# A change to a kernel

A Trainium2 kernel in raw Bass. Each change is traced through the code before it is run; then its result is given, and at the end why.

## The inputs

From the reference program:

~~~python
D_MODEL = 1024
BATCH = 1
SEQ = 256
DEPTH = 2
PLE_DIM = 256
FOX_HEADS = 8
FOX_HEAD_DIM = 64
FOX_WIDTH = FOX_HEADS * FOX_HEAD_DIM
Q_BLOCK = 128
POOL_WINDOWS = (2, 4, 8, 16)
POOL_GROUPS = 4
POOL_GROUP_DIM = 128
POOL_WIDTH = POOL_GROUPS * POOL_GROUP_DIM
GDN_HEADS = 4
GDN_HEAD_DIM = 128
GDN_WIDTH = GDN_HEADS * GDN_HEAD_DIM
GDN_CONV = 4
GDN_CHUNK = 64
N_BRANCHES = 3
IN_SPLITS = (3 * FOX_WIDTH, FOX_HEADS, POOL_WIDTH, 3 * GDN_WIDTH, GDN_HEADS, GDN_HEADS, GDN_WIDTH, N_BRANCHES * D_MODEL)
IN_WIDTH = sum(IN_SPLITS)
PEER_HEADS = 8
PEER_KEYS = 128
PEER_N_EXPERTS = PEER_KEYS * PEER_KEYS
PEER_QUERY_DIM = 256
PEER_HALF = PEER_QUERY_DIM // 2
PEER_TOPK = 16
PEER_TOKEN_BLOCK = 128
DEEPNORM_ALPHA = (2 * DEPTH) ** 0.25
DEEPNORM_BETA = (8 * DEPTH) ** -0.25
LN_EPS = 1e-5
RMS_EPS = 1e-6
L2_EPS = 1e-6
kernel_name = "hybrid_fox_pool_gdn_peer_deepnorm"
_drawn_inputs = setup_inputs
def setup_inputs(seed: int = 0) -> dict:
    key = jax.random.key(seed)
    ks = jax.random.split(key, 26)
    f32 = jnp.float32
    nrm = lambda k, shape, s: jax.random.normal(k, shape, f32) * s
    dt = jnp.exp(jax.random.uniform(ks[9], (DEPTH, GDN_HEADS), f32, math.log(1e-3), math.log(1e-1)))
    return {
        "x": nrm(ks[0], (BATCH, SEQ, D_MODEL), 1.0),
        "p": nrm(ks[1], (DEPTH, BATCH, SEQ, PLE_DIM), 1.0),
        "w_in": nrm(ks[2], (DEPTH, D_MODEL, IN_WIDTH), D_MODEL ** -0.5),
        "fox_fb": 3.0 + nrm(ks[3], (DEPTH, FOX_HEADS), 0.5),
        "pool_w": nrm(ks[4], (DEPTH, POOL_GROUPS, POOL_GROUP_DIM, POOL_GROUP_DIM), POOL_GROUP_DIM ** -0.5),
        "pool_scale": 1.0 + nrm(ks[5], (DEPTH, POOL_WIDTH), 0.1),
        "gdn_conv": nrm(ks[6], (DEPTH, GDN_CONV, 1, 3 * GDN_WIDTH), GDN_CONV ** -0.5),
        "gdn_a_log": jnp.log(jax.random.uniform(ks[7], (DEPTH, GDN_HEADS), f32, 1.0, 16.0)),
        "gdn_dt_bias": dt + jnp.log(-jnp.expm1(-dt)),
        "gdn_norm": 1.0 + nrm(ks[8], (DEPTH, GDN_HEAD_DIM), 0.05),
        "w_branch": nrm(ks[10], (DEPTH, N_BRANCHES, FOX_WIDTH, D_MODEL), FOX_WIDTH ** -0.5),
        "w_out": nrm(ks[11], (DEPTH, D_MODEL, D_MODEL), D_MODEL ** -0.5 * DEEPNORM_BETA),
        "ln1_g": 1.0 + nrm(ks[12], (DEPTH, D_MODEL), 0.05),
        "ln1_b": nrm(ks[13], (DEPTH, D_MODEL), 0.02),
        "peer_wq": nrm(ks[14], (DEPTH, D_MODEL, PEER_HEADS * PEER_QUERY_DIM), D_MODEL ** -0.5),
        "peer_k1": nrm(ks[15], (DEPTH, PEER_HEADS, PEER_KEYS, PEER_HALF), PEER_HALF ** -0.5),
        "peer_k2": nrm(ks[16], (DEPTH, PEER_HEADS, PEER_KEYS, PEER_HALF), PEER_HALF ** -0.5),
        "peer_u": nrm(ks[17], (DEPTH, PEER_N_EXPERTS, D_MODEL), D_MODEL ** -0.5),
        "peer_v": nrm(ks[18], (DEPTH, PEER_N_EXPERTS, D_MODEL), DEEPNORM_BETA),
        "ple_gate": nrm(ks[19], (DEPTH, D_MODEL, D_MODEL), D_MODEL ** -0.5),
        "ple_proj": nrm(ks[20], (DEPTH, PLE_DIM, D_MODEL), PLE_DIM ** -0.5 * DEEPNORM_BETA),
        "ln2_g": 1.0 + nrm(ks[21], (DEPTH, D_MODEL), 0.05),
        "ln2_b": nrm(ks[22], (DEPTH, D_MODEL), 0.02),
    }
def setup_inputs(seed=0):
    import zlib
    import numpy as np
    out = dict(_drawn_inputs(seed))
    spreads = {}
    factors = {}
    for name, (base, spread) in spreads.items():
        noise = np.random.default_rng([zlib.crc32(name.encode()), seed]).standard_normal(out[name].shape)
        drawn = base * np.exp(spread * noise) if base else spread * noise
        out[name] = __import__('jax').numpy.asarray(drawn.astype(out[name].dtype))
    for name, factor in factors.items():
        out[name] = (out[name] * factor).astype(out[name].dtype)
    return out
~~~

## The kernel

This version passes the check below. Parts that the changes do not touch are left out, as marked.

~~~python
from contextlib import ExitStack
import numpy as np
import concourse.bass as bass
from concourse import mybir
F32 = mybir.dt.float32
F32R = mybir.dt.float32r
U32 = mybir.dt.uint32
ALU = mybir.AluOpType
ACT = mybir.ActivationFunctionType
AX_X = mybir.AxisListType.X
P = 128
D = 1024
KT = D // P
T = 256
NB = T // P
DEPTH = 2
PLE = 256
FH, FD = 8, 64
GH, GD = 4, 128
CHUNK = 64
WINDOWS = (2, 4, 8, 16)
CONV = 4
BW = 512
EH, KEYS, TOPK = 8, 128, 16
NE = KEYS * KEYS
ALPHA = (2 * DEPTH) ** 0.25
LN_EPS, RMS_EPS, L2_EPS = 1e-5, 1e-6, 1e-6
MASKED = -1e30
LEVELS = 6
CAND_RUNS = ((0, 1, 16), (1, 1, 8), (2, 1, 5), (3, 1, 4), (4, 1, 3), (5, 3, 2), (8, 8, 1))
NCAND = sum(n * w for _, n, w in CAND_RUNS)
PIECE = 1024
RAWS, HIS = 7, 6
C_ID, C_TRI, C_ONES, C_BTRI, C_AFTER, C_ZERO, C_CMASK, C_DMASK = (i * P for i in range(8))
C_LEV = 8 * P
C_BAND = C_LEV + LEVELS * P
C_IOTA = C_BAND + 3 * 4 * P
C_SIGN = C_IOTA + 64
NCONST = C_SIGN + 16
Q_CONV, Q_PSC, Q_NORM = 0, 48, 52
Q_BIAS, Q_ALOG = 56, 72
Q_WS = 80
Q_PW = Q_WS + KT * 16
Q_PT = Q_PW + 512
NPARAM = Q_PT + 2 * T
RING = 8
RANKS = EH * TOPK
AHEAD = 2
SELECT_LINKS = 20
ROW_LINKS = TOPK
def steps():
    s = [("hT", b, q) for b in range(2) for q in range(2)]
    s += [("smallT",), ("pool", 0), ("pool", 1), ("small", 0), ("small", 1), ("softplus",)]
    s += [("gdn", 0, 0), ("gdn", 0, 1), ("cum", 0), ("cum", 1)]
    s += [("gdn", 1, 0), ("gdn", 1, 1), ("gbc", 0), ("gbc", 1)]
    s += [("gdn", 2, 0), ("gdn", 2, 1), ("pooled", 0), ("pooled", 1), ("z", 0), ("z", 1)]
    s += [("poolmix", 0), ("poolmix", 1)]
    s += [("tr", 0, 0), ("tr", 1, 0), ("tr", 2, 0), ("fq", 0), ("fq", 1)]
    s += [("t4", k, 0) for k in range(4)]
    s += [("tr", 0, 1), ("tr", 1, 1), ("tr", 2, 1), ("fk", 0), ("fk", 1)]
    s += [("t4", k, 1) for k in range(4)]
    s += [("lt", 0), ("at", 0), ("lt", 1), ("at", 1), ("fv", 0), ("fv", 1), ("t0", 0), ("t0", 1)]
    fox = []
    for b in range(2):
        for hp in range(4):
            fox.append(("fs", b, hp))
            if hp:
                fox += [("pt", b, hp - 1), ("fo", b, hp - 1)]
        fox += [("pt", b, 3), ("fo", b, 3), ("foT", b)]
    def gate(n):
        return [[("gate", n, c, b) for b in range(2)] for c in range(2)]
    def br(n):
        return [[("br", n, c, b) for b in range(2)] for c in range(2)]
    chain = []
    for lev in range(1, LEVELS):
        chain.append([("y", b, lev) for b in range(2)])
        chain.append([(k, b, lev) for b in range(2) for k in (("ty", "uy") if lev < LEVELS - 1 else ("uy",))])
    chain.append([("wT", 0), ("wT", 1)])
    for b in range(2):
        for c in range(2):
            chain.append([("vn", b, c)])
            chain.append([("o", b, c)] + ([("dS", b, c)] if (b, c) != (1, 1) else []))
        chain.append([("onorm", b)])
    fill = [fox[i:i + 3] for i in range(0, len(fox), 3)] + gate(0) + gate(1) + br(0) + [[]] + br(1) + gate(2)[:1] + [[]] + gate(2)[1:]
    tail = [("oT", 0), ("oT", 1)]
    for i in range(max(len(chain), len(fill))):
        s += chain[i] if i < len(chain) else []
        s += fill[i] if i < len(fill) else []
    s += tail
    s += sum(br(2), [])
    s += [("mT", b, q) for b in range(2) for q in range(2)]
    s += [("out", 0, 0), ("out", 0, 1), ("out", 1, 0), ("ln1", 0), ("out", 1, 1), ("ln1", 1)]
    s += [("pp", 0, 0), ("pp", 1, 0), ("h1T", 0, 0), ("h1T", 0, 1), ("pp", 0, 1), ("h1T", 1, 0), ("h1T", 1, 1), ("pp", 1, 1)]
    s += [("wq", u, p) for u in range(2) for p in range(2)] + [("sc", b, g) for g in range(2) for b in range(2)]
    s += [("select", 0), ("texp", 0), ("wq", 2, 0), ("wq", 2, 1), ("wq", 3, 0), ("wq", 3, 1)]
    s += [("sc", b, g) for g in range(2, 4) for b in range(2)]
    s += [("pg", 0, 0), ("pg", 0, 1), ("select", 1), ("texp", 1), ("pg", 1, 0), ("pg", 1, 1)]
    s += [("experts", 0), ("ln2", 0), ("experts", 1), ("ln2", 1)]
    return s
NO_BANK = {"softplus", "onorm", "ln1", "ln2", "select", "texp", "experts"}
STEPS = steps()
FILLS = [s for s in STEPS if s[0] not in NO_BANK]
NBANK = 6
def group_list():
    g = []
    for kind in ("pool", "gdn0", "gdn1", "gdn2", "z", "fq", "fk", "fv"):
        if kind in ("fq", "fk"):
# ... lines 108 to 113 left out
    for kind, n in (("gate", 0), ("gate", 1), ("br", 0), ("br", 1), ("gate", 2), ("br", 2)):
# ... lines 115 to 126 left out
GROUPS = group_list()
GROUP_OF = {step: i for i, g in enumerate(GROUPS) for step in g[0]}
PIECES = [(i, j) for i, g in enumerate(GROUPS) for j in range(len(g[2]))]
SPLIT_PIECES = [(i, j) for i, j in PIECES if GROUPS[i][1]]
COUNTED = [(i, j) for i, j in PIECES if GROUPS[i][2][j] is None]
def splits():
    order = [i for i, g in enumerate(GROUPS) if g[1]]
    at = {GROUPS[a][0][0]: b for a, b in zip(order, order[1:])}
    at["out", 1, 1] = at.pop(("out", 1, 0))
    return at
def lo_splits():
    order = [i for i, g in enumerate(GROUPS) if g[1]]
    at = {}
    for a, b in zip(order, order[1:]):
        st = GROUPS[a][0]
        early, late = st[0], st[len(st) // 2]
        if st[0] == ("out", 1, 0):
            early = late = ("out", 1, 1)
        at.setdefault(early, []).extend([(b, 0), (b, 1)])
        at.setdefault(late, []).extend([(b, 2), (b, 3)])
    return at
SPLIT_AT = splits()
LO_SPLIT_AT = lo_splits()
def build(nc, x, weights, params, lnrows, consts, experts, out):
    with ExitStack() as ctx:
        def sb(name, cols, dt=F32):
            return ctx.enter_context(nc.sbuf_tensor(name, [P, cols], dt))
        def sem(name):
            return ctx.enter_context(nc.semaphore(name))
        cst = sb("cst", NCONST)
# ... lines 157 to 159 left out
        def two_ways(name, cols):
            with nc.sbuf_tensor(name + "_r", [P, cols], F32R) as rounded:
                pass
            return sb(name, cols), rounded
# ... lines 164 to 170 left out
        arena, arena_r = two_ways("arena", 25612)
        def at(off, n):
            return arena[:, off:off + n]
# ... lines 174 to 177 left out
        fq = at(1024, 1024).rearrange("p (k t) -> p k t", k=4)
        fk = at(2048, 1024).rearrange("p (k t) -> p k t", k=4)
        fv = at(3072, 1024).rearrange("p (b n) -> p b n", b=2)
        fE = at(4096, 1024).rearrange("p (i j k) -> p i j k", i=2, j=2)
        fP = at(5120, 1024).rearrange("p (i n) -> p i n", i=2)
        fo = at(6144, 512)
        sq = at(6656, 512)
        cT = at(7168, 12 * 256).rearrange("p (k t) -> p k t", k=12)
        cin = at(10240, 4 * 259).rearrange("p (k t) -> p k t", k=4)
        lt, att, Um = (at(7168 + 1024 * i, 1024).rearrange("p (b n) -> p b n", b=2) for i in range(3))
        vnew = at(10240, 1024).rearrange("p (b n) -> p b n", b=2)
# ... lines 189 to 198 left out
        DT = at(20492, 1024).rearrange("p (b n) -> p b n", b=2)
# ... lines 200 to 220 left out
        wst, dots, gel, gw = sb("wst", 16), sb("dots", 16), sb("gel", 16), sb("gw", 16)
        tsum, trec = sb("tsum", 1), sb("trec", 1)
        smallT = at(6656, T)
        sm = sb("sm", 32)[:, :].rearrange("p (b n) -> p b n", b=2)
        spy, spe, spu, spl, spz, spd = (sb(f"sp{i}", 24)[:, :].rearrange("p (b n) -> p b n", b=2) for i in range(6))
        logs = sb("logs", 24)[:, :].rearrange("p (b n) -> p b n", b=2)
        spb, beta = sb("spb", 8)[:, :].rearrange("p (b n) -> p b n", b=2), sb("beta", 8)[:, :].rearrange("p (b n) -> p b n", b=2)
        aexp = sb("aexp", 4)
        cneg = sb("cneg", 24)[:, :].rearrange("p (b n) -> p b n", b=2)
# ... lines 230 to 233 left out
        fmax, fsum, frs = (sb(n, 16)[:, :].rearrange("p (b n) -> p b n", b=2) for n in ("fmax", "fsum", "frs"))
        oss, ors = (sb(n, 8)[:, :].rearrange("p (b n) -> p b n", b=2) for n in ("oss", "ors"))
        bst, mv, rstd = sb("bst", 12), sb("mv", 2), sb("rstd", 1)
        psum = ctx.enter_context(nc.psum_tensor("psum", [P, NBANK, 512], F32))
        acc = ctx.enter_context(nc.psum_tensor("acc", [P, D], F32))
        ident = cst[:, C_ID:C_ID + P]
        tri = cst[:, C_TRI:C_TRI + P]
        tri_ones = cst[:, C_TRI:C_TRI + 2 * P]
        ones = cst[:, C_ONES:C_ONES + P]
        btri = cst[:, C_BTRI:C_BTRI + P]
        after = cst[:, C_AFTER:C_AFTER + P]
        zero = cst[:, C_ZERO:C_ZERO + P]
        fmask = cst[:, C_ZERO:C_ZERO + 2 * P]
        dmask = cst[:, C_DMASK:C_DMASK + P]
        def lev(i):
            return cst[:, C_LEV + i * P:C_LEV + (i + 1) * P]
        def band(kind, g):
            return cst[:, C_BAND + (4 * kind + g) * P:][:, 0:P]
        def heads(ap, n=GH):
            return ap.rearrange("p (h d) -> p h d", h=n)
        def over(ap, n):
            return ap.unsqueeze(2).broadcast_to([ap.shape[0], ap.shape[1], n])
        def each(ap, n):
            return ap.unsqueeze(1).broadcast_to([ap.shape[0], n, ap.shape[1]])
        ident_in, consts_in, out_sent = sem("ident_in"), sem("consts_in"), sem("out_sent")
# ... lines 259 to 263 left out
        act_hi_ready, small_hi_ready, small_lo_ready = (sem(n) for n in ("act_hi_ready", "small_hi_ready", "small_lo_ready"))
        bank_filled = [sem(f"bank_filled{i}") for i in range(NBANK)]
        bank_drained = [sem(f"bank_drained{i}") for i in range(NBANK)]
        dve_step, act_step, pe_step = sem("dve_step"), sem("act_step"), sem("pe_step")
        sp_neg, sp_exp, sp_one, sp_ln, logs_ready = (sem(n) for n in ("sp_neg", "sp_exp", "sp_one", "sp_ln", "logs_ready"))
        ecum_ready, dt_ready, conv_ready, silu_ready = (sem(n) for n in ("ecum_ready", "dt_ready", "conv_ready", "silu_ready"))
        sq_ready, ss_ready, rs_ready = (sem(n) for n in ("sq_ready", "ss_ready", "rs_ready"))
        u_init, x1_ready, x_ready = (sem(n) for n in ("u_init", "x1_ready", "x_ready"))
        fmax_ready, fexp_ready = sem("fmax_ready"), sem("fexp_ready")
        oss_ready, ors_ready, on_ready = (sem(n) for n in ("oss_ready", "ors_ready", "on_ready"))
        merged_ready, var_ready, rstd_ready = (sem(n) for n in ("merged_ready", "var_ready", "rstd_ready"))
        h1_ready, h2_ready = sem("h1_ready"), sem("h2_ready")
        top_ready, texp_ready, idx_ready = (sem(n) for n in ("top_ready", "texp_ready", "idx_ready"))
# ... lines 277 to 280 left out
        def place(L, step):
            n = L * len(FILLS) + FILLS.index(step)
            return n % NBANK, n // NBANK
        def bank(L, step):
            return psum[:, place(L, step)[0], :]
        def filled(L, step):
            b, use = place(L, step)
            return bank_filled[b], use + 1
        def drained(L, step):
            b, use = place(L, step)
            return bank_drained[b], use + 1
        def loaded(L, piece):
            n = L * len(PIECES) + PIECES.index(piece)
            return piece_in[n % RAWS], 16 * (n // RAWS + 1)
        def used(L, piece):
            step = GROUPS[piece[0]][2][piece[1]]
            if step is None:
                return piece_used, L * len(COUNTED) + COUNTED.index(piece) + 1
            return filled(L, step)
        def raw_slot(L, piece):
            return (L * len(PIECES) + PIECES.index(piece)) % RAWS
        def split_number(L, piece):
            return L * len(SPLIT_PIECES) + SPLIT_PIECES.index(piece)
        def lo_ready(L, piece):
            return w_lo_ready, split_number(L, piece) + 1
        def split_at(L, step):
            if step not in SPLIT_AT:
                return []
            g = SPLIT_AT[step]
            return [(L, (g, j)) for j in range(len(GROUPS[g][2]))]
        def first_group(L):
            return [(L, (0, j)) for j in range(len(GROUPS[0][2]))] if L < DEPTH else []
        HI_STEPS = [st for st in FILLS if st[0] in ("hT", "h1T", "mT", "poolmix", "foT", "oT")]
        def hi_count(L, step):
            return L * len(HI_STEPS) + HI_STEPS.index(step) + 1
        def split_target(step):
            kind = step[0]
            if kind in ("hT", "h1T", "mT"):
                _, b, q = step
                return [hT[:, i, 4 * q:4 * q + 4, b * P:(b + 1) * P] for i in range(2)]
            if kind == "poolmix":
                return [brT[:, 0, i, 2 * step[1]:2 * step[1] + 2, :] for i in range(2)]
            b = step[1]
            return [brT[:, 1 if kind == "foT" else 0, i, :, b * P:(b + 1) * P] for i in range(2)]
        block = ctx.enter_context(nc.Block())
        @block.sync
        def _(sp):
            sp.dma_start(cst[:, C_ID:C_ID + P], consts[:, C_ID:C_ID + P]).then_inc(ident_in, 16)
            for b in range(NB):
                sp.dma_start(h[:, b, :], x[b * P:(b + 1) * P, :]).then_inc(x_in[b], 16)
            stream = [(L, piece) for L in range(DEPTH) for piece in PIECES]
            for n, (L, piece) in enumerate(stream):
                if n >= RAWS:
                    sp.wait_ge(*used(*stream[n - RAWS]))
                if n == 4:
                    sp.dma_start(cst[:, C_ID + P:], consts[:, C_ID + P:]).then_inc(consts_in, 16)
                sp.dma_start(raw[:, n % RAWS, :], weights[L * len(PIECES) + PIECES.index(piece)]).then_inc(piece_in[n % RAWS], 16)
            for b in range(NB):
                sp.wait_ge(h2_ready, (DEPTH - 1) * NB + b + 1)
                sp.dma_start(out[b * P:(b + 1) * P, :], h[:, b, :]).then_inc(out_sent, 16)
            sp.wait_ge(out_sent, 16 * NB)
        @block.gpsimd
        def _(pool):
            pool.dma_start(par[:, :], params[0]).then_inc(params_in, 16)
            pool.dma_start(lnr[:, :], lnrows[0, 0]).then_inc(ln_in, 16)
            pool.sem_inc(row_used, RING)
            for L in range(DEPTH):
                for step in STEPS:
                    kind = step[0]
                    if step == ("hT", 0, 0):
                        pool.wait_ge(small_hi_ready, L + 1)
                        nc.gpsimd.tensor_tensor(w_small[:, 1, :], par[:, Q_WS:Q_WS + KT * 16], w_small[:, 0, :].bitcast(F32), ALU.subtract).then_inc(small_lo_ready, 1)
                        if L == 0:
                            pool.wait_ge(consts_in, 16)
                    if kind == "y" and step[2] < LEVELS - 1:
                        _, b, l = step
                        pool.wait_ge(*filled(L, step))
                        nc.gpsimd.tensor_tensor(heads(Xm[:, b, :]), heads(lt[:, b, :]), each(lev(l + 1), GH), ALU.mult).then_inc(x_ready, 1)
                    if step == ("select", 0):
                        pool.wait_ge(h1_ready, NB * (L + 1))
                        pool.dma_start(lnr[:, :], lnrows[L, 1]).then_inc(ln_in, 16)
                    if kind == "experts":
                        b = step[1]
                        n0 = (L * NB + b) * RANKS
                        pool.wait_ge(*filled(L, ("sc", 1, 3)))
                        with pool.Fori(0, EH) as r:
                            for i in range(TOPK):
                                pool.wait_ge(row_used, r * TOPK + (n0 + i + 1))
                                pool.nop(nofuse=True)
                                if i == 0:
                                    pool.wait_ge(idx_ready, r + ((L * NB + b) * EH + 1))
                                    pool.nop(nofuse=True)
                                if b == 0 and i == RING - 2:
                                    pool.wait_ge(*filled(L, ("pg", 1, 1)))
                                if i % RING == 0:
                                    nc.gpsimd.tensor_copy(stage[:, i:i + RING], idxu[:, bass.ds(r * TOPK + (b * RANKS + i), RING)]).then_inc(idx_staged, 1)
                                    pool.wait_ge(idx_staged, r * 2 + ((L * NB + b) * 2 * EH + i // RING + 1))
                                    pool.nop(nofuse=True)
                                nc.gpsimd.indirect_dma_start(
                                    slots[i % RING][:, :], None, experts[:, :],
                                    bass.IndirectOffsetOnAxis(stage[:, i:i + 1], 0)).then_inc(slot_in[i % RING], 16)
                        if b == 0 and L + 1 < DEPTH:
                            pool.wait_ge(*filled(L, ("pp", 1, 1)))
                            pool.dma_start(par[:, :], params[L + 1]).then_inc(params_in, 16)
                    if kind == "ln2" and step[1] == 1 and L + 1 < DEPTH:
                        pool.wait_ge(h2_ready, NB * (L + 1))
                        pool.dma_start(lnr[:, :], lnrows[L + 1, 0]).then_inc(ln_in, 16)
        @block.tensor
        def _(pe):
            mm, tp = nc.tensor.matmul, nc.tensor.transpose
            links = [0]
            pe.wait_ge(ident_in, 16)
            def split(L, g, j):
                n = split_number(L, (g, j))
                pe.wait_ge(*lo_ready(L, (g, j)))
                return w_hi[:, n % HIS, :], w_lo[:, raw_slot(L, (g, j)), :]
            def whole(L, g, j):
                pe.wait_ge(*loaded(L, (g, j)))
                return raw[:, raw_slot(L, (g, j)), :]
            def read(L, g, j, last):
                if GROUPS[g][2][j] is None:
                    last.then_inc(piece_used, 1)
            def mm3(dst, left, right, start, stop):
                mm(dst, left[0], right[0], start=start, stop=False)
                mm(dst, left[0], right[1], start=False, stop=False)
                return mm(dst, left[1], right[0], start=False, stop=stop)
            def token_major(L, g, pieces, src, blocks, kt, uses):
                for j in pieces:
                    w = split(L, g, j)
                    for ps, b in blocks:
                        for i in range(2):
                            k = 2 * (j - pieces[0]) + i
                            last = mm3(ps, [src[:, i2, k, b * P:(b + 1) * P] for i2 in range(2)], [x[:, i * 512:(i + 1) * 512] for x in w], k == 0, k == kt - 1)
                        if j == pieces[-1]:
                            ends[b] = last
                    if uses and j != pieces[-1]:
                        read(L, g, j, last)
            def feature_major(L, g, ps, p):
                for i in range(2):
                    w = split(L, g, 2 * p + i)
                    for k in range(KT):
                        last = mm3(ps[:, i * T:(i + 1) * T], [x[:, k * P:(k + 1) * P] for x in w], [hT[:, i2, k, :] for i2 in range(2)], k == 0, k == KT - 1)
                    if i == 0:
                        read(L, g, 2 * p, last)
                return last
            ends = [None, None]
            for L in range(DEPTH):
                for step in FILLS + [("experts", 0), ("experts", 1)]:
                    kind = step[0]
                    if kind == "experts":
# ... lines 431 to 434 left out
                        for c in range(2):
                            mm(acc[:, c * 512:(c + 1) * 512], zero, cst[:, 0:512], start=True, stop=False)
                        def weigh(r, i, ends):
                            pe.wait_ge(diag_ready, r * TOPK + (n0 + i + 2))
                            pe.nop(nofuse=True)
                            for c in range(2):
                                last = mm(acc[:, c * 512:(c + 1) * 512], diag[:, i % 4, :], slots[i % RING][:, D + c * 512:D + (c + 1) * 512], start=False, stop=ends)
                            last.then_inc(acc_filled if ends else row_used, 1)
                        with pe.Fori(0, EH - 1) as r:
                            for i in range(TOPK):
# ... lines 445 to 449 left out
                        continue
                    bk, use = place(L, step)
                    ps = psum[:, bk, :]
                    both = kind in ("pool", "z", "fv", "gate", "br", "pg") or kind == "out" and step[1] == 0
                    blocks = [(ps, step[-1])]
                    if both and step[-1]:
                        ends[1].then_inc(bank_filled[bk], 1)
                        continue
                    if use:
# ... lines 459 to 501 left out
                        mm(ps[:, 0:8], tri, logs[:, b, 0:8], start=not b, stop=True)
                        mm(ps[:, 8:12], btri, logs[:, b, 8:12], start=True, stop=True)
                        last = mm(ps[:, 12:16], after, logs[:, b, 8:12], start=True, stop=True)
                    elif kind == "gbc":
                        b = step[1]
                        for hd in range(GH):
                            last = mm(ps[:, hd * P:(hd + 1) * P], logs[:, b, 8 + hd:9 + hd].broadcast_to([P, P]), btri, start=True, stop=True)
                    elif kind == "pooled":
                        pe.wait_ge(*drained(L, ("pool", 1)))
                        for i in range(2):
                            g = 2 * step[1] + i
# ... lines 513 to 603 left out
                        for hd in range(GH):
                            last = tp(ps[:, hd * P:(hd + 1) * P], om[:, b, hd * P:(hd + 1) * P], ident)
                    elif kind == "fs":
                        _, b, hp = step
                        if hp == 0:
                            pe.wait_ge(*drained(L, ("fq", 1)))
                            pe.wait_ge(*drained(L, ("fk", 1)))
                        width = (b + 1) * P
                        for j in range(2):
                            hd = 2 * hp + j
                            rows = slice(j * FD, (j + 1) * FD)
                            if j:
                                links[0] += 1
                                last.then_inc(pe_step, 1)
                                pe.wait_ge(pe_step, links[0])
                            mm(ps[:, j * T:j * T + width], fq[rows, hp, b * P:(b + 1) * P], fk[rows, hp, 0:width], start=True, stop=False)
                            last = mm(ps[:, j * T:j * T + width], logs[:, 0, hd:hd + 1].broadcast_to([P, P]), tri_ones[:, 0:width], start=False, stop=b == 0)
                            if b:
                                last = mm(ps[:, j * T + P:(j + 1) * T], logs[:, 1, hd:hd + 1].broadcast_to([P, P]), tri, start=False, stop=True)
                    elif kind == "pt":
                        _, b, hp = step
                        pe.wait_ge(fexp_ready, 2 * (L * 8 + b * 4 + hp + 1))
# ... lines 626 to 629 left out
                    elif kind == "fo":
                        _, b, hp = step
                        pe.wait_ge(*drained(L, ("pt", b, hp)))
                        pe.wait_ge(*drained(L, ("fv", 1)))
                        for j in range(2):
                            hd = 2 * hp + j
# ... lines 636 to 679 left out
        def _(act):
            AC = nc.scalar.activation
            links = [0]
            def link(ins, r=None):
                links[0] += 1
                ins.then_inc(act_step, 1)
                act.wait_ge(act_step, links[0] if r is None else r * ROW_LINKS + links[0])
                if r is not None:
                    act.nop(nofuse=True)
            def inv_sqrt(dst, src, tmp, ready):
                link(AC(tmp, src, ACT.Ln))
                AC(dst, tmp, ACT.Exp, scale=-0.5).then_inc(ready, 1)
            def split_hi(L, piece):
                n = split_number(L, piece)
                act.wait_ge(*loaded(L, piece))
                if n >= HIS:
                    m = n - HIS
                    act.wait_ge(*used(m // len(SPLIT_PIECES), SPLIT_PIECES[m % len(SPLIT_PIECES)]))
                AC(w_hi[:, n % HIS, :], raw[:, raw_slot(L, piece), :], ACT.Copy).then_inc(w_hi_ready, 1)
            act.sem_inc(dot_used, TOPK)
            for L in range(DEPTH):
                for step in STEPS:
# ... lines 702 to 790 left out
                    if kind == "tr":
                        _, k3, b = step
                        if k3 < 2:
                            n = L * 4 + b * 2 + k3 + 1
                            act.wait_ge(*filled(L, step))
                            if n > 1:
                                act.wait_ge(ss_ready, n - 1)
                            AC(sq, ps, ACT.Square).then_inc(sq_ready, 1)
                            act.wait_ge(ss_ready, n)
                            inv_sqrt(rsq[:, b, 4 * k3:4 * k3 + 4], ssq[:, b, 4 * k3:4 * k3 + 4], ssq[:, b, 4 * k3:4 * k3 + 4], rs_ready)
                        continue
                    if kind == "fs":
                        _, b, hp = step
                        act.wait_ge(fmax_ready, L * 8 + b * 4 + hp + 1)
                        for j in range(2):
                            hd = 2 * hp + j
                            e = fE[:, hp % 2, j, 0:(b + 1) * P]
                            AC(e, e, ACT.Exp, bias=fmax[:, b, hd:hd + 1], accum_out=fsum[:, b, hd:hd + 1]).then_inc(fexp_ready, 1)
                        continue
                    if kind == "fo":
                        continue
                    act.wait_ge(*filled(L, step))
                    if step in HI_STEPS:
                        hi, _ = split_target(step)
# ... lines 815 to 822 left out
                        continue
                    elif kind == "smallT":
                        last = AC(smallT[0:16, :], ps[0:16, 0:T], ACT.Copy)
                    elif kind == "pool":
                        last = AC(poolx[:, step[1], :], ps, ACT.Copy)
                    elif kind == "gdn":
                        _, u, p = step
# ... lines 830 to 881 left out
        def _(dve):
            TT, TS, STT, CP = nc.vector.tensor_tensor, nc.vector.tensor_scalar, nc.vector.scalar_tensor_tensor, nc.vector.tensor_copy
            links = [0]
            def link(ins, r=None):
                links[0] += 1
                ins.then_inc(dve_step, 1)
                dve.wait_ge(dve_step, links[0] if r is None else r * SELECT_LINKS + links[0])
                if r is not None:
                    dve.nop(nofuse=True)
# ... lines 891 to 960 left out
            def layer_norm(r, b, n, ready):
                for _ in norm(r, b, n, ready):
                    pass
            def split_lo(L, piece):
                n, s = split_number(L, piece), raw_slot(L, piece)
                dve.wait_ge(w_hi_ready, n + 1)
                TT(w_lo[:, s, :], raw[:, s, :], w_hi[:, n % HIS, :].bitcast(F32), ALU.subtract).then_inc(w_lo_ready, 1)
            dve.sem_inc(diag_ready, 1)
            for L in range(DEPTH):
                for step in STEPS:
# ... lines 971 to 1157 left out
                    elif kind in ("ty", "uy"):
                        b = step[1]
                        m = Tm if kind == "ty" else Um
                        dve.wait_ge(*filled(L, step))
                        TT(m[:, b, :], m[:, b, :], ps, ALU.add).then_inc(done, 1)
                    elif kind == "dS":
                        _, b, c = step
                        n = 2 * b + c
                        dve.wait_ge(*filled(L, step))
                        if n == 0:
                            last = CP(Sm[:, 1, :], ps)
                        else:
                            for hd in range(GH):
                                cs = slice(hd * P, (hd + 1) * P)
                                last = STT(Sm[:, (n + 1) % 2, cs], Sm[:, n % 2, cs], egl[:, b, 2 * hd + c:2 * hd + c + 1], ps[:, cs], ALU.mult, ALU.add)
                        last.then_inc(done, 1)
                    elif kind == "fs":
                        _, b, hp = step
                        w = (b + 1) * P
                        dve.wait_ge(*filled(L, step))
                        if hp >= 2:
                            dve.wait_ge(*filled(L, ("pt", b, hp - 2)))
                        elif b:
                            dve.wait_ge(*filled(L, ("pt", 0, hp + 2)))
                        for j in range(2):
                            hd = 2 * hp + j
                            last = STT(fE[:, hp % 2, j, 0:w], ps[:, j * T:j * T + w], cneg[:, b, hd:hd + 1], fmask[:, T - w:T], ALU.add, ALU.add)
                        last.then_inc(done, 1)
                        dve.wait_ge(*drained(L, step))
                        nc.vector.tensor_reduce(fmax[:, b, 2 * hp:2 * hp + 2], fE[:, hp % 2, :, 0:w], AX_X, ALU.max, negate=True).then_inc(fmax_ready, 1)
                    elif kind == "fo":
                        _, b, hp = step
                        dve.wait_ge(fexp_ready, 2 * (L * 8 + b * 4 + hp + 1))
                        link(nc.vector.reciprocal(frs[:, b, 2 * hp:2 * hp + 2], fsum[:, b, 2 * hp:2 * hp + 2]))
                        if b and hp == 0:
                            dve.wait_ge(*filled(L, ("foT", 0)))
                        dve.wait_ge(*filled(L, step))
                        TT(fo[:, hp * P:(hp + 1) * P].rearrange("p (j d) -> p j d", j=2), ps[:, 0:P].rearrange("p (j d) -> p j d", j=2), over(frs[:, b, 2 * hp:2 * hp + 2], FD), ALU.mult).then_inc(done, 1)
                    elif kind == "br":
                        _, n, c, b = step
                        cs = slice(c * 512, (c + 1) * 512)
                        g = gates[:, n % 2, b, c * 512:(c + 1) * 512]
                        dve.wait_ge(*filled(L, step))
                        dve.wait_ge(*drained(L, ("gate", n, c, b)))
                        if n == 0:
                            TT(merged[:, b, cs], ps, g, ALU.mult).then_inc(done, 1)
# ... lines 1204 to 1225 left out
def constants():
    c = np.zeros((P, NCONST), np.float32)
    r, t = np.arange(P)[:, None], np.arange(P)[None, :]
    same = r // CHUNK == t // CHUNK
    c[:, C_ID:C_ID + P] = r == t
    c[:, C_TRI:C_TRI + P] = r <= t
    c[:, C_ONES:C_ONES + P] = 1
    c[:, C_BTRI:C_BTRI + P] = (r <= t) & same
    c[:, C_AFTER:C_AFTER + P] = (r > t) & same
    c[:, C_CMASK:C_CMASK + P] = np.where(t <= r, 0, MASKED)
    c[:, C_DMASK:C_DMASK + P] = np.where((t >= r) & same, 0, MASKED)
    for i in range(LEVELS):
        s = 1 << i
        c[:, C_LEV + i * P:C_LEV + (i + 1) * P] = -1.0 * ((r // (2 * s) == t // (2 * s)) & (t // s % 2 == 1) & (r // s % 2 == 0))
    for g, w in enumerate(WINDOWS):
        for kind, (rb, tb) in enumerate(((0, 0), (0, 1), (1, 1))):
            rr, tt = r + rb * P, t + tb * P
            inside = (rr <= tt) & (rr > tt - w)
            c[:, C_BAND + (4 * kind + g) * P:][:, :P] = np.where(inside, 1.0 / np.minimum(tt + 1, w), 0) - (rr == tt)
    c[:, C_IOTA:C_IOTA + 64] = np.arange(64)
    c[:, C_SIGN:C_SIGN + 8] = -1
    c[:, C_SIGN + 8:C_SIGN + 12] = 1
    return c
def k_tiles(w):
    k, n = w.shape
    return w.reshape(k // P, P, n).transpose(1, 0, 2).reshape(P, -1)
def kernel(x, p, w_in, fox_fb, pool_w, pool_scale, gdn_conv, gdn_a_log, gdn_dt_bias, gdn_norm, w_branch, w_out,
# ... lines 1253 to 1269 left out
    params = np.zeros((DEPTH, P, NPARAM), np.float32)
    lnrows = np.empty((DEPTH, 2, P, 2 * D), np.float32)
    for L in range(DEPTH):
        def put(step, w, by_tile=False):
            g = GROUP_OF[step]
            n = L * len(PIECES) + PIECES.index((g, 0))
            for j in range(len(GROUPS[g][2])):
                pieces[n + j] = k_tiles(w[:, j * P:(j + 1) * P]) if by_tile else k_tiles(w[j * 2 * P:(j + 1) * 2 * P])
        w = w_in[L]
        for step, start in zip((("pool", 0), ("gdn", 0, 0), ("gdn", 1, 0), ("gdn", 2, 0), ("z", 0), ("fq", 0), ("fk", 0), ("fv", 0)), columns):
# ... lines 1280 to 1305 left out
        lnrows[L, 0] = np.concatenate([ln1_g[L], ln1_b[L]])
        lnrows[L, 1] = np.concatenate([ln2_g[L], ln2_b[L]])
    experts = np.concatenate([peer_u.reshape(DEPTH * NE, D), peer_v.reshape(DEPTH * NE, D)], 1)
    arrays = {"x": np.ascontiguousarray(x[0]), "weights": pieces, "params": params, "lnrows": lnrows,
              "consts": constants(), "experts": experts}
    nc = bacc.Bacc("TRN2", target_bir_lowering=False, num_devices=1)
    args = [nc.dram_tensor(n + "_dram", a.shape, F32, kind="ExternalInput").ap() for n, a in arrays.items()]
    out = nc.dram_tensor("out_dram", (T, D), F32, kind="ExternalOutput").ap()
    build(nc, *args, out)
    r = run_bass_kernel_spmd(nc, [{n + "_dram": a for n, a in arrays.items()}], core_ids=[0])
    return r.results[0]["out_dram"].reshape(1, T, D)
~~~

## The check

Each version is built for the chip and then run in the instruction-level simulator with its race detector on. The run must end, and the outputs must be finite and agree with the reference within bounds. A version can fail by a data race, a semaphore race, a deadlock, NaN or inf, wrong values, a read of memory that it has not written, or a refusal by the build. The simulator fills memory that was never written with NaN and refuses most reads of bytes that still belong to an earlier tile. The race detector takes semaphore waits and drains, with what follows from them, as order. Queue order serves between TensorE's matmuls and transposes, except in the row-tile case below; on another engine it does not order a compute instruction's write after an earlier compute instruction's read, whatever the distance. It also counts as data races, when nothing orders them, two engines on one PSUM bank and 32-partition quadrant, reads included; two matmuls from different row tiles of one tiling mode into one bank and quadrant; and two Pool instructions in which different Q7 cores both read or both write the same 16 partitions, the cores being counted from each operand's start partition. A wait on an engine's compute instruction covers its earlier compute instructions. Most reads of SBUF or PSUM bytes last written under another tensor's name are refused, padding included.

## Change 1, to the kernel above

~~~diff
--- before.py
+++ after.py
@@ -51,7 +51,7 @@
 def steps():
     s = [("hT", b, q) for b in range(2) for q in range(2)]
     s += [("smallT",), ("pool", 0), ("pool", 1), ("small", 0), ("small", 1), ("softplus",)]
-    s += [("gdn", 0, 0), ("gdn", 0, 1), ("cum", 0), ("cum", 1)]
+    s += [("gdn", 0, 0), ("gdn", 0, 1), ("cum", 0), ("cum", 1), ("cumT",)]
     s += [("gdn", 1, 0), ("gdn", 1, 1), ("gbc", 0), ("gbc", 1)]
     s += [("gdn", 2, 0), ("gdn", 2, 1), ("pooled", 0), ("pooled", 1), ("z", 0), ("z", 1)]
     s += [("poolmix", 0), ("poolmix", 1)]
@@ -63,10 +63,10 @@
     fox = []
     for b in range(2):
         for hp in range(4):
-            fox.append(("fs", b, hp))
+            fox.append([("fs", b, hp, j) for j in range(2)])
             if hp:
-                fox += [("pt", b, hp - 1), ("fo", b, hp - 1)]
-        fox += [("pt", b, 3), ("fo", b, 3), ("foT", b)]
+                fox += [[("pt", b, hp - 1)], [("fo", b, hp - 1)]]
+        fox += [[("pt", b, 3)], [("fo", b, 3)], [("foT", b)]]
     def gate(n):
         return [[("gate", n, c, b) for b in range(2)] for c in range(2)]
     def br(n):
@@ -81,7 +81,7 @@
             chain.append([("vn", b, c)])
             chain.append([("o", b, c)] + ([("dS", b, c)] if (b, c) != (1, 1) else []))
         chain.append([("onorm", b)])
-    fill = [fox[i:i + 3] for i in range(0, len(fox), 3)] + gate(0) + gate(1) + br(0) + [[]] + br(1) + gate(2)[:1] + [[]] + gate(2)[1:]
+    fill = [sum(fox[i:i + 3], []) for i in range(0, len(fox), 3)] + gate(0) + gate(1) + br(0) + [[]] + br(1) + gate(2)[:1] + [[]] + gate(2)[1:]
     tail = [("oT", 0), ("oT", 1)]
     for i in range(max(len(chain), len(fill))):
         s += chain[i] if i < len(chain) else []
@@ -147,7 +147,7 @@
     return at
 SPLIT_AT = splits()
 LO_SPLIT_AT = lo_splits()
-def build(nc, x, weights, params, lnrows, consts, experts, out):
+def build(nc, x, weights, params, lnrows, consts, experts, cum_rows, out):
     with ExitStack() as ctx:
         def sb(name, cols, dt=F32):
             return ctx.enter_context(nc.sbuf_tensor(name, [P, cols], dt))
@@ -182,6 +182,8 @@
         fP = at(5120, 1024).rearrange("p (i n) -> p i n", i=2)
         fo = at(6144, 512)
         sq = at(6656, 512)
+        ckeys = at(18444, 2048).rearrange("p (h t) -> p h t", h=FH)
+        cdiag = at(20492, 1024).rearrange("p (h t) -> p h t", h=FH)
         cT = at(7168, 12 * 256).rearrange("p (k t) -> p k t", k=12)
         cin = at(10240, 4 * 259).rearrange("p (k t) -> p k t", k=4)
         lt, att, Um = (at(7168 + 1024 * i, 1024).rearrange("p (b n) -> p b n", b=2) for i in range(3))
@@ -221,6 +223,7 @@
         wst, dots, gel, gw = sb("wst", 16), sb("dots", 16), sb("gel", 16), sb("gw", 16)
         tsum, trec = sb("tsum", 1), sb("trec", 1)
         smallT = at(6656, T)
+        cumT = at(6656, T)
         sm = sb("sm", 32)[:, :].rearrange("p (b n) -> p b n", b=2)
         spy, spe, spu, spl, spz, spd = (sb(f"sp{i}", 24)[:, :].rearrange("p (b n) -> p b n", b=2) for i in range(6))
         logs = sb("logs", 24)[:, :].rearrange("p (b n) -> p b n", b=2)
@@ -243,7 +246,7 @@
         btri = cst[:, C_BTRI:C_BTRI + P]
         after = cst[:, C_AFTER:C_AFTER + P]
         zero = cst[:, C_ZERO:C_ZERO + P]
-        fmask = cst[:, C_ZERO:C_ZERO + 2 * P]
+        cmask = cst[:, C_CMASK:C_CMASK + P]
         dmask = cst[:, C_DMASK:C_DMASK + P]
         def lev(i):
             return cst[:, C_LEV + i * P:C_LEV + (i + 1) * P]
@@ -264,12 +267,13 @@
         act_hi_ready, small_hi_ready, small_lo_ready = (sem(n) for n in ("act_hi_ready", "small_hi_ready", "small_lo_ready"))
         bank_filled = [sem(f"bank_filled{i}") for i in range(NBANK)]
         bank_drained = [sem(f"bank_drained{i}") for i in range(NBANK)]
-        dve_step, act_step, pe_step = sem("dve_step"), sem("act_step"), sem("pe_step")
+        dve_step, act_step = sem("dve_step"), sem("act_step")
         sp_neg, sp_exp, sp_one, sp_ln, logs_ready = (sem(n) for n in ("sp_neg", "sp_exp", "sp_one", "sp_ln", "logs_ready"))
         ecum_ready, dt_ready, conv_ready, silu_ready = (sem(n) for n in ("ecum_ready", "dt_ready", "conv_ready", "silu_ready"))
         sq_ready, ss_ready, rs_ready = (sem(n) for n in ("sq_ready", "ss_ready", "rs_ready"))
         u_init, x1_ready, x_ready = (sem(n) for n in ("u_init", "x1_ready", "x_ready"))
         fmax_ready, fexp_ready = sem("fmax_ready"), sem("fexp_ready")
+        cum_out, ckeys_in, cdiag_in, cmask_added = (sem(n) for n in ("cum_out", "ckeys_in", "cdiag_in", "cmask_added"))
         oss_ready, ors_ready, on_ready = (sem(n) for n in ("oss_ready", "ors_ready", "on_ready"))
         merged_ready, var_ready, rstd_ready = (sem(n) for n in ("merged_ready", "var_ready", "rstd_ready"))
         h1_ready, h2_ready = sem("h1_ready"), sem("h2_ready")
@@ -352,6 +356,20 @@
                         nc.gpsimd.tensor_tensor(w_small[:, 1, :], par[:, Q_WS:Q_WS + KT * 16], w_small[:, 0, :].bitcast(F32), ALU.subtract).then_inc(small_lo_ready, 1)
                         if L == 0:
                             pool.wait_ge(consts_in, 16)
+                    if kind == "cumT":
+                        pool.wait_ge(*drained(L, step))
+                        pool.dma_start(cum_rows[L], cumT[0:FH, :]).then_inc(cum_out, 16)
+                    if step == ("at", 1):
+                        pool.wait_ge(cum_out, 16 * (L + 1))
+                        pool.wait_ge(*filled(L, ("t4", 3, 1)))
+                        every = cum_rows[L].unsqueeze(0)
+                        pool.wait_ge(*drained(L, ("at", 1)))
+                        pool.dma_start(cdiag, every[:, :, 0:P].broadcast_to([P, FH, P])).then_inc(cdiag_in, 16)
+                        pool.dma_start(ckeys, every.broadcast_to([P, FH, T])).then_inc(ckeys_in, 16)
+                        pool.wait_ge(cdiag_in, 16 * (L + 1))
+                        nc.gpsimd.tensor_tensor(cdiag, cdiag, each(cmask, FH), ALU.add).then_inc(cmask_added, 1)
+                        pool.wait_ge(ckeys_in, 16 * (L + 1))
+                        nc.gpsimd.tensor_tensor(ckeys[:, :, P:T], ckeys[:, :, P:T], each(cmask, FH), ALU.add).then_inc(cmask_added, 1)
                     if kind == "y" and step[2] < LEVELS - 1:
                         _, b, l = step
                         pool.wait_ge(*filled(L, step))
@@ -388,7 +406,6 @@
         @block.tensor
         def _(pe):
             mm, tp = nc.tensor.matmul, nc.tensor.transpose
-            links = [0]
             pe.wait_ge(ident_in, 16)
             def split(L, g, j):
                 n = split_number(L, (g, j))
@@ -450,7 +467,7 @@
                         continue
                     bk, use = place(L, step)
                     ps = psum[:, bk, :]
-                    both = kind in ("pool", "z", "fv", "gate", "br", "pg") or kind == "out" and step[1] == 0
+                    both = kind in ("fs", "pool", "z", "fv", "gate", "br", "pg") or kind == "out" and step[1] == 0
                     blocks = [(ps, step[-1])]
                     if both and step[-1]:
                         ends[1].then_inc(bank_filled[bk], 1)
@@ -502,6 +519,9 @@
                         mm(ps[:, 0:8], tri, logs[:, b, 0:8], start=not b, stop=True)
                         mm(ps[:, 8:12], btri, logs[:, b, 8:12], start=True, stop=True)
                         last = mm(ps[:, 12:16], after, logs[:, b, 8:12], start=True, stop=True)
+                    elif kind == "cumT":
+                        mm(ps[0:FH, 0:T], logs[:, 0, 0:FH], tri_ones, start=True, stop=False)
+                        last = mm(ps[0:FH, P:T], logs[:, 1, 0:FH], tri, start=False, stop=True)
                     elif kind == "gbc":
                         b = step[1]
                         for hd in range(GH):
@@ -604,22 +624,14 @@
                         for hd in range(GH):
                             last = tp(ps[:, hd * P:(hd + 1) * P], om[:, b, hd * P:(hd + 1) * P], ident)
                     elif kind == "fs":
-                        _, b, hp = step
+                        _, b, hp, j = step
                         if hp == 0:
                             pe.wait_ge(*drained(L, ("fq", 1)))
                             pe.wait_ge(*drained(L, ("fk", 1)))
                         width = (b + 1) * P
-                        for j in range(2):
-                            hd = 2 * hp + j
+                        for ps2, j in blocks:
                             rows = slice(j * FD, (j + 1) * FD)
-                            if j:
-                                links[0] += 1
-                                last.then_inc(pe_step, 1)
-                                pe.wait_ge(pe_step, links[0])
-                            mm(ps[:, j * T:j * T + width], fq[rows, hp, b * P:(b + 1) * P], fk[rows, hp, 0:width], start=True, stop=False)
-                            last = mm(ps[:, j * T:j * T + width], logs[:, 0, hd:hd + 1].broadcast_to([P, P]), tri_ones[:, 0:width], start=False, stop=b == 0)
-                            if b:
-                                last = mm(ps[:, j * T + P:(j + 1) * T], logs[:, 1, hd:hd + 1].broadcast_to([P, P]), tri, start=False, stop=True)
+                            ends[j] = mm(ps2[:, 0:width], fq[rows, hp, b * P:(b + 1) * P], fk[rows, hp, 0:width], start=True, stop=True)
                     elif kind == "pt":
                         _, b, hp = step
                         pe.wait_ge(fexp_ready, 2 * (L * 8 + b * 4 + hp + 1))
@@ -795,12 +807,16 @@
                             act.wait_ge(*filled(L, step))
                             if n > 1:
                                 act.wait_ge(ss_ready, n - 1)
+                            if step == ("tr", 0, 0):
+                                act.wait_ge(cum_out, 16 * (L + 1))
                             AC(sq, ps, ACT.Square).then_inc(sq_ready, 1)
                             act.wait_ge(ss_ready, n)
                             inv_sqrt(rsq[:, b, 4 * k3:4 * k3 + 4], ssq[:, b, 4 * k3:4 * k3 + 4], ssq[:, b, 4 * k3:4 * k3 + 4], rs_ready)
                         continue
                     if kind == "fs":
-                        _, b, hp = step
+                        _, b, hp, j = step
+                        if j == 0:
+                            continue
                         act.wait_ge(fmax_ready, L * 8 + b * 4 + hp + 1)
                         for j in range(2):
                             hd = 2 * hp + j
@@ -823,6 +839,8 @@
                         continue
                     elif kind == "smallT":
                         last = AC(smallT[0:16, :], ps[0:16, 0:T], ACT.Copy)
+                    elif kind == "cumT":
+                        last = AC(cumT[0:FH, :], ps[0:FH, 0:T], ACT.Copy)
                     elif kind == "pool":
                         last = AC(poolx[:, step[1], :], ps, ACT.Copy)
                     elif kind == "gdn":
@@ -1172,19 +1190,21 @@
                                 last = STT(Sm[:, (n + 1) % 2, cs], Sm[:, n % 2, cs], egl[:, b, 2 * hd + c:2 * hd + c + 1], ps[:, cs], ALU.mult, ALU.add)
                         last.then_inc(done, 1)
                     elif kind == "fs":
-                        _, b, hp = step
+                        _, b, hp, j = step
                         w = (b + 1) * P
+                        hd = 2 * hp + j
+                        if j == 0 and hp == 0:
+                            dve.wait_ge(cmask_added, 2 * L + b + 1)
                         dve.wait_ge(*filled(L, step))
-                        if hp >= 2:
+                        if j == 0 and hp >= 2:
                             dve.wait_ge(*filled(L, ("pt", b, hp - 2)))
-                        elif b:
+                        elif j == 0 and b:
                             dve.wait_ge(*filled(L, ("pt", 0, hp + 2)))
-                        for j in range(2):
-                            hd = 2 * hp + j
-                            last = STT(fE[:, hp % 2, j, 0:w], ps[:, j * T:j * T + w], cneg[:, b, hd:hd + 1], fmask[:, T - w:T], ALU.add, ALU.add)
-                        last.then_inc(done, 1)
-                        dve.wait_ge(*drained(L, step))
-                        nc.vector.tensor_reduce(fmax[:, b, 2 * hp:2 * hp + 2], fE[:, hp % 2, :, 0:w], AX_X, ALU.max, negate=True).then_inc(fmax_ready, 1)
+                        STT(fE[:, hp % 2, j, 0:w], ps[:, 0:w], cneg[:, b, hd:hd + 1], ckeys[:, hd, :] if b else cdiag[:, hd, :], ALU.add, ALU.add).then_inc(done, 1)
+                        if j:
+                            dve.wait_ge(*drained(L, ("fs", b, hp, 0)))
+                            dve.wait_ge(*drained(L, step))
+                            nc.vector.tensor_reduce(fmax[:, b, 2 * hp:2 * hp + 2], fE[:, hp % 2, :, 0:w], AX_X, ALU.max, negate=True).then_inc(fmax_ready, 1)
                     elif kind == "fo":
                         _, b, hp = step
                         dve.wait_ge(fexp_ready, 2 * (L * 8 + b * 4 + hp + 1))
@@ -1310,7 +1330,8 @@
               "consts": constants(), "experts": experts}
     nc = bacc.Bacc("TRN2", target_bir_lowering=False, num_devices=1)
     args = [nc.dram_tensor(n + "_dram", a.shape, F32, kind="ExternalInput").ap() for n, a in arrays.items()]
+    cum_rows = nc.dram_tensor("cum_dram", (DEPTH, FH, T), F32, kind="Internal").ap()
     out = nc.dram_tensor("out_dram", (T, D), F32, kind="ExternalOutput").ap()
-    build(nc, *args, out)
+    build(nc, *args, cum_rows, out)
     r = run_bass_kernel_spmd(nc, [{n + "_dram": a for n, a in arrays.items()}], core_ids=[0])
     return r.results[0]["out_dram"].reshape(1, T, D)
~~~

### Trace

1. Hunks in order.
- `steps()`: adds `("cumT",)` after `("cum", 1)`; each `("fs", b, hp)` becomes two steps with j. `fox` is now a list of lists, flattened by `sum`.
- `build` gains `cum_rows`, an Internal DRAM tensor (2, 8, 256).
- New views: `ckeys` arena 18444–20492, `cdiag` 20492–21516 (the bytes of `DT`), `cumT` 6656–6912 (the bytes of `smallT` and `sq`).
- `fmask` becomes `cmask`; `pe_step` and PE `links` go; four semaphores come.
- Pool: one store of `cumT`, two broadcast loads, two masked adds.
- PE: `fs` joins `both`; `cumT` gets two matmuls; `fs` loses the `logs` matmuls.
- ACT: a `cum_out` wait before `sq`, `fs` acts at j = 1, `cumT` copy.
- DVE: one STT per `fs` step, the reduce at j = 1.
- `kernel` passes the DRAM tensor.

2. Step list. Per b, `fox` has 4 + 6 + 3 = 13 entries, 26 in all, as when it was flat. Slices of three give the same nine fill groups, so interleaving with `chain` is unchanged. FILLS grows by 1 + 8 = 9 a layer; `place` follows by formula. The two `fs` steps of a pair are adjacent in one inner list, so they take banks n % 6 and (n + 1) % 6, always distinct.

3. Values. Before, PSUM held qk + Σ logs[r]·tri_ones[r,t]. Does `cumT` equal that sum? `mm(ps[0:FH, 0:T], logs[:, 0, 0:FH], tri_ones, start=True)` gives, for head row h, the running sum of block 0 up to t for t < 128 and its total for t ≥ 128. `mm(ps[0:FH, P:T], logs[:, 1, 0:FH], tri, start=False)` adds block 1's running sum at columns 128–255. The first matmul's start clears the bits of the bank's quadrant 0 and sets columns 0–255, so the second accumulates; both have K = 128, hence no row-tile conflict. The sign is the same: plus cum[t], then plus `cneg`. The values agree.

4. Mask. `fmask[:, T - w:T]` was cmask alone for w = 128 and zero|cmask for w = 256. Now b = 0 reads `cdiag[:, hd, :]`, cum[0:128] + cmask, 128 wide; b = 1 reads `ckeys[:, hd, :]`, 256 wide, with cmask added only to `[:, :, P:T]`. The shapes match w, and hd = 2·hp + j indexes the 8 rows. The STT has one PSUM tensor and one SBUF tensor, which is legal. Equivalent.

5. `cumT` bytes. Does ACT overwrite `smallT` while PE still reads it? `small` steps come earlier on PE, and ACT's generic `act.wait_ge(*filled(L, step))` for `cumT` waits for a later PE matmul, covering them. Then Pool does `wait_ge(*drained(L, step))` and stores `cumT[0:FH, :]`, exactly the rows ACT wrote. The next printed writer is `AC(sq, ps, ACT.Square)` at `("tr", 0, 0)`, behind `act.wait_ge(cum_out, 16 * (L + 1))`. All later Squares follow it. The printed accesses close.

6. DRAM. Store to `cum_rows[L]`, then Pool's `wait_ge(cum_out, 16 * (L + 1))`, then the loads. The Trainium skill's DMA page says only the completion count orders one DMA after another, and that full count is waited. Each of `cum_out`, `cdiag_in` and `ckeys_in` has one DMA in flight: 16 at L = 0, 32 at L = 1. Could ACT's wait for 16 meet the layer 1 increment? That DMA is issued after ACT drains layer 1's `cumT`, after its own wait. No semaphore race.

7. `cdiag` over `DT`. Who still reads `DT`? By its name and `dt_ready` the `lt`/`at` drains do, though those lines are left out. Pool waits `drained(L, ("at", 1))`, after which every earlier instruction of the draining engine is covered, and `("lt", 1)`'s PE fill too. A later `DT` read would have to be in unseen lines. `ckeys` covers 18444–20492; its other views are among left-out lines. The wait on `filled(L, ("t4", 3, 1))` names the PE readers, and the `at` wait also covers the matmuls of `lt` and `at`. A chain-stage buffer in that range cannot be excluded, nor is it shown. The total of 21516 is inside 25612; 25612 − 21516 = 4096.

8. Pool adds. Before `cdiag` is read: `wait_ge(cdiag_in, ...)`; before `ckeys`: `ckeys_in`. `cmask` came with `consts_in`, waited by Pool in layer 0. Both adds start at partition 0 for all operands, so each Q7 core stays on its own 16 partitions. All operands are SBUF. DVE waits `cmask_added` ≥ 2L + 1 for b = 0 and 2L + 2 for b = 1: 1, 2, 3, 4. The first increment belongs to the `cdiag` add, the second to `ckeys`. Matches.

9. PE pair. `fs` at j = 0 issues both matmuls: rows 0–63 into its bank and rows 64–127 into the next. Removing `pe_step` removed the order between row tiles; is it still needed? The targets `ps2` are different banks, so no same-bank conflict. The second bank's drain wait and its append to `blocks` lie in left-out lines, as does the increment on `ends[0]`; existing `both` kinds such as ("pool", p) need precisely these, with step[-1] as block. At j = 1 `ends[1].then_inc(bank_filled[bk], 1)` signals the second bank. `last` is not set by the new branch, which is consistent with `token_major` setting `ends`.

10. Bank deadlock. The pair at fills n, n + 1 needs drains of n − 6 and n − 5. DVE and ACT drain in STEPS order. DVE's `fs` at hp ≥ 2 waits for `pt` hp − 2, which precedes it; b = 1, hp = 0 waits for `pt` (0, 2), also earlier. Pool's new waits at `("at", 1)` need only earlier fills and drains; its next duty, x_ready at `y`, comes afterward. No cycle.

11. DVE and ACT per pair. STT j = 0 increments its own bank's drained, STT j = 1 the other; the reduce waits both: `drained(L, ("fs", b, hp, 0))` and `drained(L, step)`. `fmax_ready` rises once per hp, so the count L·8 + b·4 + hp + 1 holds: 1 first, 16 last. ACT skips j = 0 and at j = 1 waits that count, then runs two Exps, two `fexp_ready`, as `pt` and `fo` expect. The `fE` slot's reuse is guarded at j = 0, ahead of both STTs: `pt` hp − 2 filled implies Exp done, which implies the reduce done.

12. Layer 1 reuse. `DT` is rewritten at layer 1's `gbc`; layer 0's DVE `fs` reads precede DVE's merging and `ln2`, which layer 1's `hT` depends on. Ordered. Leftover uses of `fmask`, `pe_step` or a three-part ("fs", …) tuple could only be in unseen lines; the removed PE link was written inline, in `fs` alone among printed lines.

13. Weighing. No fault follows from the printed lines. The riskiest access is the broadcast load into `ckeys`/`cdiag` over other views' bytes; `pool.wait_ge(*drained(L, ("at", 1)))` closes it for `DT`, and the unseen owners of 18444–20492 remain the doubt. A race or wrong values there would be the first failure. The forecast is a pass.

Verdict before the run: it passes the check (chance of passing: 75 in 100).

### Result

The version passed the check. It also gave the right result on a Trainium2 chip.

## Why change 1 passed

A near version failed with a data race:

~~~text
RaceCondition: Single-core race (core 0)
WRITE(arena) without proper synchronization with prior op READ(arena) that updates cum_out to 16, but this WRITE only waited on cum_out >= 0. The prior op is SDMA packets on SWDGE queue 0 (qPoolDynamic) engines 0,1,2,3,4,5,6,7 (#2 on engine 0).
Prior Instruction I-479 :  PL DMACopy wait:S[bank_drained1]>=3 out=[dt.float32@cum_dram_set:[[256, 8], [1, 256]]] in=[dt.float32@arena_set+6656:[[25612, 8], [1, 256]]] queue=qPoolDynamic mode=Copy oob_is_err=True cce_op=AluOpType.bypass single_packet=False ant_dge_precooked=False  update:S[cum_out]+=16
[cut]
~~~

From that version to this one:

~~~diff
--- before.py
+++ after.py
@@ -808,4 +808,6 @@
                             if n > 1:
                                 act.wait_ge(ss_ready, n - 1)
+                            if step == ("tr", 0, 0):
+                                act.wait_ge(cum_out, 16 * (L + 1))
                             AC(sq, ps, ACT.Square).then_inc(sq_ready, 1)
                             act.wait_ge(ss_ready, n)
~~~

The easiest place to break is the short life of `cumT = at(6656, T)`, which shares its bytes with `sq = at(6656, 512)`. ACT copies `cumT`. Pool waits for that drain and issues `pool.dma_start(cum_rows[L], cumT[0:FH, :]).then_inc(cum_out, 16)`. The store may read those bytes long after ACT has moved on.

ACT's next printed write there is `AC(sq, ps, ACT.Square)` at `("tr", 0, 0)`. Its other waits, `filled(L, step)` and `ss_ready`, concern PE and the square sums, not the store. Pool's own wait on `cum_out` comes only at `("at", 1)`. So `act.wait_ge(cum_out, 16 * (L + 1))` supplies the missing order: 16 in layer 0, 32 in layer 1.

The near version lacks exactly that wait. Its message names the prior operation, the DMA reading `arena_set+6656` on 8 partitions by 256 columns into `cum_dram_set`, and says the write had waited only for `cum_out >= 0`. The writer's instruction is cut off; it is likely the Square, since the differing lines guard that one. The deciding rule comes from the message, a write needs order after a DMA's read, and the Trainium skill agrees that a DMA's full completion count is what gives it.

The trace in hindsight. The forecast was right. Step 5 decided it: it paired the store from `cumT` with the Square into `sq` and closed it with the `cum_out` wait. 

Step 13 ranked the `ckeys`/`cdiag` load as the riskiest access, while the near version broke at the place step 5 closed. Steps 7, 9 and 12 rest on left-out lines: the views under 18444–20492, the appending to `blocks` with the `ends[0]` increment, and the writer of `DT`. That the `t4` wait "names the PE readers" is a guess. The pass settles these doubts for the check, and leftover uses of `fmask` or three-part `fs` tuples too. The correct result on the chip is also recorded.

To carry over. When a new buffer reuses scratch bytes and a DMA stores it out, find the next writer of those bytes on every engine and check that it is ordered after the store's read, as by a wait for the store's full completion count, its own or one that it follows, not only after the engine that filled the buffer.
